# A change to a kernel

A Trainium2 kernel in raw Bass. Each change is traced through the code before it is run; then its result is given, and at the end why.

## The inputs

From the reference program:

~~~python
D_MODEL = 1024
BATCH = 1
SEQ = 1024
DEPTH = 2
D_MIX = D_MODEL
DN_HEADS = 4
DN_DK = 128
DN_DV = 128
DN_CONV = 4
DN_CHUNK = 64
DN_WIDTH = DN_HEADS * DN_DV
DN_KEY_WIDTH = DN_HEADS * DN_DK
GLA_HEADS = 4
GLA_DK = 64
GLA_DV = 128
GLA_GATE_RANK = 16
GLA_TAU = 16.0
GLA_CHUNK = 16
GLA_WIDTH = GLA_HEADS * GLA_DV
GLA_KEY_WIDTH = GLA_HEADS * GLA_DK
IN_SIZES = (DN_KEY_WIDTH, DN_KEY_WIDTH, DN_WIDTH,
            DN_WIDTH,
            DN_HEADS, DN_HEADS,
            GLA_KEY_WIDTH, GLA_KEY_WIDTH, GLA_WIDTH,
            GLA_WIDTH,
            GLA_GATE_RANK)
D_IN_PROJ = 3 * 512 + 512 + 4 + 4 + 256 + 256 + 512 + 512 + 16
DEEPNORM_ALPHA = (2.0 * DEPTH) ** 0.25
DEEPNORM_BETA = (8.0 * DEPTH) ** -0.25
NORM_EPS = 1e-6
GRID_W = 64
N_HEADS = 16
HEAD_DIM = D_MODEL // N_HEADS
NA_ROWS = 8
NA_COLS = 16
NA_QCOLS = NA_COLS
NA_KCOLS = 2 * NA_COLS
GQA_KV_HEADS = 4
GQA_GROUP = N_HEADS // GQA_KV_HEADS
Q_BLOCK = 128
ROPE_THETA = 10000.0
N_GROUPS = 4
TOP_K = 2
def setup_inputs(seed=0):
    out = dict(first_inputs(seed))
    for name, value in second_inputs(seed + 1).items():
        if name != "x":
            out[name + "_2"] = value
    return out
def setup_inputs(seed=0):
    import zlib
    import numpy as np
    out = dict(_drawn_inputs(seed))
    spreads = {}
    factors = {'gla_gate_b': 3.873,
     'dn_norm_g': 7.421,
     'gla_norm_g': 6.919,
     'ada_b_2': 4.082,
     'na_rpb_2': 8.0,
     'gqa_q_norm_2': 33.707,
     'gqa_k_norm_2': 28.215,
     'moe_b_group_2': 8.0,
     'moe_b_expert_2': 6.409}
    for name, (base, spread) in spreads.items():
        noise = np.random.default_rng([zlib.crc32(name.encode()), seed]).standard_normal(out[name].shape)
        drawn = base * np.exp(spread * noise) if base else spread * noise
        out[name] = __import__('jax').numpy.asarray(drawn.astype(out[name].dtype))
    for name, factor in factors.items():
        out[name] = (out[name] * factor).astype(out[name].dtype)
    return out
~~~

## The kernel

This version passes the check below. Parts that the changes do not touch are left out, as marked.

~~~python
import itertools
import numpy as np
import concourse.bass as bass
from concourse import mybir
F32 = mybir.dt.float32
I32 = mybir.dt.int32
ALU = mybir.AluOpType
ACT = mybir.ActivationFunctionType
AX = mybir.AxisListType
P = 128
SEQ = 1024
D = 1024
NT = SEQ // P
NK = D // P
HALF = 512
DEPTH = 2
ALPHA = (2.0 * DEPTH) ** 0.25
NEG = -1e30
NA_ROWS, NA_COLS, NA_KEY_ROWS, NA_KEY_COLS = 8, 16, 12, 32
NA_KEYS = NA_KEY_ROWS * NA_KEY_COLS
DN_HEADS, GLA_HEADS, DN_DK, GLA_DK, GLA_DV, RANK = 4, 4, 128, 64, 128, 16
# ... lines 22 to 60 left out
    for n, first in enumerate((np.maximum(column - 8, 0), column, np.minimum(column + 8, 16))):
        t[:, K_COLS + n * NA_KEY_COLS:K_COLS + (n + 1) * NA_KEY_COLS] = np.where((key >= first) & (key < first + 16), 0, NEG)
    key = i[:, :NA_KEY_ROWS]
    for n, first in enumerate((np.maximum(row - 4, 0), np.minimum(row, 4))):
# ... lines 65 to 75 left out
class Steps:
    def __init__(self, engine, semaphore):
        self.engine, self.semaphore, self.count = engine, semaphore, 0
    def settle(self, instruction):
        self.count += 1
        instruction.then_inc(self.semaphore, 1)
        self.engine.wait_ge(self.semaphore, self.count)
# ... lines 83 to 93 left out
    m.ps = nc.alloc_psum_tensor("ps", [P, 8, HALF], F32)
    m.const = sb("const", [P, K_WIDTH])
    m.x_tok = sb("x_tok", [P, NT, D])
    m.xT = sb("xT", [P, NK, SEQ])
    m.mixT = sb("mixT", [P, NK, SEQ])
    m.work = sb("work", [P, 20 * SEQ])
# ... lines 100 to 114 left out
def more_memory(nc, m):
# ... lines 116 to 121 left out
    m.x_dram = nc.dram_tensor("scratch_x", [SEQ, D], F32, kind="Internal").ap()
    m.one, m.eps6, m.eps5 = sb("one", [P, 1]), sb("eps6", [P, 1]), sb("eps5", [P, 1])
# ... lines 124 to 128 left out
    m.mods = nc.dram_tensor("scratch_mods", [DEPTH, 6 * D], F32, kind="Internal").ap()
# ... lines 130 to 132 left out
    m.index = sb("index", [P, QUARTERS], I32)
# ... lines 134 to 136 left out
    m.spare = sb("spare", [P, 3 * HALF + 2 * HD + 512])
# ... lines 138 to 150 left out
MOD_PAIRS = (0, 1, 2, 3, 4, 6)
BEGUN_OUT, BEGUN_TILES = 6, 4
# ... lines 153 to 158 left out
        for name, bank in DELTA_PIECES if kind == DELTA else GATED_PIECES:
# ... lines 160 to 162 left out
def advance(work, n):
    for _ in range(n):
        next(work, None)
# ... lines 166 to 169 left out
def halves(ap):
    return [ap[:, half * HALF:(half + 1) * HALF] for half in range(2)]
# ... lines 172 to 187 left out
    b.X, b.XT, b.BT, b.T1 = unit[15], unit[16], unit[17:19], unit[19]
    b.wT, b.u, b.vn = b.BT[0], b.T1, b.X
    b.raw, b.kT, b.qT, b.vT = unit[20:23], unit[23], unit[24], unit[25]
# ... lines 191 to 211 left out
    b.S, b.rT = m.state, m.rows[64:64 + RANK, :]
# ... lines 213 to 222 left out
def hybrid_stage(nc, m, l, a):
# ... lines 224 to 241 left out
    x_back, z_silued, c_ready, upper_ready = (s[f"signal_{n}"] for n in range(71, 75))
# ... lines 243 to 257 left out
        bank, n = place[job, name]
# ... lines 259 to 261 left out
        bank, n = place[job, name]
# ... lines 263 to 267 left out
    with nc.Block() as block:
        @block.sync
        def _(sp):
# ... lines 271 to 327 left out
            for job, kind in enumerate(JOBS[1:], 1):
                before = job - 1
                pairs = iter(range(len(MOD_PAIRS) * (job - 2), len(MOD_PAIRS) * (job - 1)) if job >= 2 else ())
# ... lines 331 to 366 left out
        def _(pe):
# ... lines 368 to 506 left out
            def norm_sums(job):
                first = norms_before[job]
# ... lines 509 to 675 left out
            first = prologue(0)
# ... lines 677 to 697 left out
        def _(act):
# ... lines 699 to 791 left out
            def norm_roots(job):
                first = norms_before[job]
# ... lines 794 to 901 left out
            first = prologue(0)
# ... lines 903 to 911 left out
        def _(pool):
            st = Steps(pool, s["pool_step"])
# ... lines 914 to 966 left out
        def _(dve):
            st = Steps(dve, s["dve_step"])
# ... lines 969 to 1043 left out
            def mix(job):
                first, g = norms_before[job], job - DN_HEADS
# ... lines 1046 to 1057 left out
            def modulate(j, slot):
# ... lines 1059 to 1070 left out
            def delta_body(j, work):
# ... lines 1072 to 1095 left out
                for c in range(NT):
                    at = slice(c * P, (c + 1) * P)
                    dve.wait_ge(ws_ready, NT * j + c + 1)
                    dve.tensor_tensor(b.vn[:, at], b.u[:, at], m.ps[:, 2, c % 2 * P:(c % 2 + 1) * P],
                                      ALU.subtract).then_inc(vn_ready, 1)
# ... lines 1101 to 1109 left out
            def gated_body(j, work):
# ... lines 1111 to 1113 left out
                def exponent(n):
                    size = 2 * LEVELS[n]
                    blocks = B.rearrange("p (b n) -> p b n", n=size)
# ... lines 1117 to 1145 left out
                for i in range(n_levels + 1):
# ... lines 1147 to 1154 left out
                    if i == 4:
                        dve.tensor_tensor(chunks(b.k_dec), chunks(B)[:, :, P - 1:P].to_broadcast([P, NT, P]), chunks(B),
                                          ALU.subtract).then_inc(kd_diff, 1)
# ... lines 1158 to 1176 left out
            for n, (t, g) in enumerate(groups):
                if n % 2 == 0:
                    dve.wait_ge(turned_x, n + 1)
                    dve.tensor_copy(m.xT[:, 4 * g:4 * g + 4, t * P:(t + 1) * P], chunks(m.ps[:, n % 6, :])).then_inc(
# ... lines 1181 to 1203 left out
            first = prologue(0)
# ... lines 1205 to 1219 left out
    for dst, src in rows:
        sp.dma_start(dst, src.partition_broadcast(P)).then_inc(semaphore, 16)
def load_out_weights(sp, m, w_out, semaphore):
    for k in range(0, NK, 2):
        sp.dma_start(m.xT[:, k:k + 2, :], w_out[k * P:(k + 2) * P, :].rearrange("(k p) n -> p k n", p=P)).then_inc(
            semaphore, 16)
def out_stage(nc, m, ln_g, ln_b, eps, gate=None, modulate=None, x_store=None, background=None, begun=0):
# ... lines 1227 to 1236 left out
    with nc.Block() as block:
        @block.sync
        def _(sp):
            if gate is not None:
                load_rows(sp, [(gate_row, gate)], gate_loaded)
            load_rows(sp, [(g_row, ln_g), (b_row, ln_b)], rows_loaded)
            if modulate is not None:
                load_rows(sp, [(scale_row, modulate[1]), (shift_row, modulate[0])], shift_loaded)
            if background is not None:
                background(sp)
        @block.tensor
        def _(pe):
            def turn(n):
                pe.wait_ge(h_done if modulate is not None else x_done, n + 1)
                if n:
                    pe.wait_ge(copied, 2 * n)
                src = h[n % 3] if modulate is not None else m.x_tok[:, order[n], :]
                for half in range(2):
                    for k in range(4):
                        last = pe.transpose(m.ps[:, 6 + half, k * P:(k + 1) * P],
                                            src[:, (4 * half + k) * P:(4 * half + k + 1) * P], ident(m))
                    last.then_inc(turned, 1)
            for n, t in enumerate(order):
                if n >= 3:
                    pe.wait_ge(y_taken, n - 2)
                first = 0 if t == 0 else begun if t in part_of else 0
                for half in range(2):
                    for k in range(begun if t < BEGUN_TILES else 0, NK):
                        last = pe.matmul(m.ps[:, 2 * (n % 3) + half, :], m.mixT[:, k, t * P:(t + 1) * P],
                                         m.xT[:, k, half * HALF:(half + 1) * HALF],
                                         start=(k == first), stop=(k == NK - 1))
                last.then_inc(y_ready, 1)
                if n >= 2:
                    turn(n - 2)
            turn(NT - 2)
            turn(NT - 1)
        @block.scalar
        def _(act):
            def copy_out(n):
                t = order[n]
                for half in range(2):
                    act.wait_ge(turned, 2 * n + half + 1)
                    act.copy(m.mixT[:, 4 * half:4 * half + 4, t * P:(t + 1) * P],
                             chunks(m.ps[:, 6 + half, :])).then_inc(copied, 1)
            act.preload_act_table_set("natural_log_exp_and_others")
            for n, t in enumerate(order):
                root = m.cols[:, t:t + 1]
                act.wait_ge(var_ready, n + 1)
                act.activation(root, m.moments[:, t, 1:2], ACT.Ln, bias=eps[:]).then_inc(ln_ready, 1)
                act.wait_ge(ln_ready, n + 1)
                act.activation(root, root, ACT.Exp, scale=-0.5).then_inc(root_ready, 1)
                if n >= 2:
                    copy_out(n - 2)
                if x_store is not None:
                    act.wait_ge(x_done, n + 1)
                    act.dma_start(x_store[t * P:(t + 1) * P, :], m.x_tok[:, t, :]).then_inc(x_stored, 16)
            copy_out(NT - 2)
            copy_out(NT - 1)
            if x_store is not None:
                act.wait_ge(x_stored, 16 * NT)
        @block.vector
        def _(dve):
# ... lines 1299 to 1303 left out
            for n, t in enumerate(order):
# ... lines 1305 to 1327 left out
                dve.scalar_tensor_tensor(x, x, m.moments[:, t, 0:1], g_row, ALU.subtract, ALU.mult).then_inc(centred, 1)
# ... lines 1329 to 1341 left out
    m.xT, m.mixT = m.mixT, m.xT
HD = 64
GRID = 64
def relative_bias(sp, m, a):
# ... lines 1346 to 1351 left out
    zeros = m.work[0:NA_COLS, 14 * SEQ + HALF:14 * SEQ + HALF + 12 * NA_KEY_COLS]
    for first in (0, 244, 248, 252):
        sp.dma_start(m.bias_dram[:, first:first + 4, :, :].rearrange("c r t k -> c (r t k)"), zeros).then_inc(s["stored"], 16)
    with sp.Fori(0, NA_COLS) as i:
        for kind in range(3):
            dst = m.bias_dram[bass.ds((NA_COLS - 1) - i, 1), 4:244, kind, :]
            sp.dma_start(dst.rearrange("a (j p) k -> p (a j) k", p=120),
# ... lines 1359 to 1365 stand in the diff
BIAS_LOADS = 16 * NA_ROWS
MOVES = 16 * 16
OUT_BEGUN = ((0, 0, 6), (0, 1, 7), (1, 0, 2))
def neighbourhood_stage(nc, m, a):
    s = m.sem
    loaded = s["loaded_a"], s["loaded_b"], s["loaded_c"]
    bias_loaded, moved, masked = (s["loaded_d"], s["loaded_e"]), s["prefetched"], s["signal_0"]
# ... lines 1373 to 1379 stand in the diff
    at = [8 * SEQ]
    def take(n):
        at[0] += n
        assert at[0] <= 20 * SEQ
        return m.work[:, at[0] - n:at[0]]
    v_tiles = [take(16 * P).rearrange("p (g b n) -> p g b n", b=HALF_TILES, n=P) for _ in range(2)]
    bias = [take(6 * NA_KEYS).rearrange("p (h r n) -> p h r n", h=2, n=3 * NA_KEY_COLS) for _ in range(2)]
    prob = [[take(NA_KEYS) for _ in range(2)] for _ in range(2)]
    probT = take(2 * NA_KEYS).rearrange("p (h n) -> p h n", h=2)
# ... lines 1389 to 1394 stand in the diff
            def load_weights(j, pair):
                load_columns(sp, w[j], a["na_w_qkv_2"][0], pair * P + (2 - j) * D, P, loaded[j])
            def load_bias(u):
                pair, half = divmod(u, 2)
                for row in range(NA_ROWS):
                    first = 4 + pair * 30 + 7 - 4 * half - row
                    src = m.bias_dram[:, first:first + 30, :, :].rearrange("c (h r) t k -> c h (r t k)", h=2)
                    sp.dma_start(bias[u % 2][row * NA_COLS:(row + 1) * NA_COLS, :, :, :].rearrange("p h r n -> p h (r n)"),
                                 src[:, :, 0:3 * NA_KEYS]).then_inc(bias_loaded[u % 2], 16)
            def move_values(pair):
                tiles = v.rearrange("p (g e n) -> p e g n", e=2, n=P)
                for row in range(4):
                    for b, first in enumerate(NA_FIRST_KEY):
                        src = row % 2 * GRID + first
                        sp.dma_start(v_tiles[pair % 2][row * NA_KEY_COLS:(row + 1) * NA_KEY_COLS, :, b, :],
                                     tiles[src:src + NA_KEY_COLS, row // 2, :, :]).then_inc(moved, 16)
            for j in range(3):
                load_weights(j, 0)
            for pair in range(pairs):
                if pair:
                    sp.wait_ge(biased, 2 * NT * (pair - 1) + NT)
                load_bias(2 * pair)
                sp.wait_ge(projected, PIECES * pair + 2)
                if pair + 1 < pairs:
# ... lines 1419 to 1452 stand in the diff
                        for n in range(4 * NK):
                            t, k = 4 * j + n // NK, n % NK
                            last = pe.matmul(m.ps[:, bank, n // NK * P:(n // NK + 1) * P],
                                             m.xT[:, k, t * P:(t + 1) * P], w[0][:, k, :],
                                             start=(k == 0), stop=(k == NK - 1))
                            if n == 4 * NK - 1:
                                last.then_inc(projected, 1)
                            if n % 4 == 3:
                                yield
            def scores(i):
                pair, t = divmod(i, NT)
# ... lines 1464 to 1471 stand in the diff
                    last = pe.matmul(m.ps[:, head, 0:NA_KEYS].rearrange("p (r c) -> p r c", c=NA_KEY_COLS),
                                     q[pair % 2][d, t * P:(t + 1) * P],
                                     keys[:, 4 * half:4 * half + NA_KEY_ROWS,
                                          NA_FIRST_KEY[b]:NA_FIRST_KEY[b] + NA_KEY_COLS], start=True, stop=True)
                last.then_inc(scored, 1)
            def turn(i):
# ... lines 1478 to 1481 left out
                for head, done in enumerate((turned_a, turned_b)):
# ... lines 1483 to 1485 left out
                    last.then_inc(done, 1)
            def weigh(i):
                pair, t = divmod(i, NT)
                half, tile = divmod(t, HALF_TILES)
                blocks = NA_KEYS // P
# ... lines 1491 to 1502 left out
            def begin_out():
                pe.wait_ge(out_loaded, 16 * (NK // 2))
                for t, half, bank in OUT_BEGUN:
                    for k in range(pairs - 1):
                        pe.matmul(m.ps[:, bank, :], m.mixT[:, k, t * P:(t + 1) * P], m.xT[:, k, half * HALF:(half + 1) * HALF],
# ... lines 1508 to 1512 left out
            for i in range(count):
                pair, t = divmod(i, NT)
                if t == 0:
                    work = project(pair + 1) if pair + 1 < pairs else begin_out()
# ... lines 1517 to 1543 stand in the diff
                    p = prob[i % 2][head]
                    act.activation(p, p, ACT.Exp, bias=top[:, column(i, head)], scale=-1.0,
                                   accum_out=total[:, column(i, head)]).then_inc(exponent, 1)
            for piece in range(PIECES):
                evict(piece)
# ... lines 1549 to 1555 stand in the diff
                    for piece in range(done[0], done[1]):
                        evict(PIECES + piece)
                act.wait_ge(turned_a, i + 1)
                if i:
                    act.wait_ge(weighed, i)
                act.copy(probT[:, 0, :], m.ps[:, 3, 0:NA_KEYS]).then_inc(copied_a, 1)
# ... lines 1562 to 1570 stand in the diff
                tile = bias[u % 2][:, head, :, :]
                masks.settle(dve.scalar_tensor_tensor(tile, tile, -1.0, each_chunk(columns_of, NA_KEY_ROWS),
                                                      ALU.mult, ALU.subtract))
                masks.settle(dve.tensor_tensor(tile, tile, spread(rows, 3 * NA_KEY_COLS), ALU.subtract))
            def add_bias(i):
                pair, t = divmod(i, NT)
                half, b = divmod(t, HALF_TILES)
# ... lines 1578 to 1580 left out
                for head in range(2):
                    by_rows = [ap.rearrange("p (r c) -> p r c", c=NA_KEY_COLS) for ap in
                               (prob[i % 2][head], m.ps[:, head, 0:NA_KEYS])]
                    kind = slice(NA_KIND[b] * NA_KEY_COLS, (NA_KIND[b] + 1) * NA_KEY_COLS)
# ... lines 1585 to 1598 left out
            def finish(i):
                pair, t = divmod(i, NT)
                half, b = divmod(t, HALF_TILES)
                tokens = m.mixT[:, pair, half * HALF:(half + 1) * HALF].rearrange("p (r c) -> p r c", c=GRID)
                dve.wait_ge(weighed, i + 1)
                dve.tensor_copy(tokens[:, :, b * NA_COLS:(b + 1) * NA_COLS],
# ... lines 1605 to 1624 stand in the diff
ROPE_HALF = 16
def rope_table():
    t = np.arange(SEQ, dtype=np.int32)
    pos = np.stack([t // GRID, t % GRID], axis=-1).astype(np.float32)
# ... lines 1629 to 1635 left out
GQA_WIDE, GQA_BEGUN = (GROUP + 2) * HD, NT // 2
def first_bank(piece):
# ... lines 1638 to 1667 left out
def load_group_weights(sp, weights, w, g, semaphores):
    for (dst, col, n), semaphore in zip(((slice(0, 4 * HD), g * 4 * HD, 4 * HD),
                                         (slice(4 * HD, 5 * HD), g * HD + D, HD),
                                         (slice(5 * HD, 6 * HD), g * HD + (D + KV_HEADS * HD), HD)), semaphores):
        load_columns(sp, w[:, :, dst], weights, col, n, semaphore)
def grouped_query_stage(nc, m, a):
    s = m.sem
    loaded, tables = s["loaded_a"], s["loaded_b"]
# ... lines 1676 to 1694 left out
    with nc.Block() as block:
        @block.sync
        def _(sp):
            sp.dma_start(gain_q, a["gqa_q_norm_2"][0].partition_broadcast(P)).then_inc(tables, 16)
            sp.dma_start(gain_k, a["gqa_k_norm_2"][0].partition_broadcast(P)).then_inc(tables, 16)
            sp.dma_start(rope, a["rope"].rearrange("(t p) n -> p t n", p=P)).then_inc(tables, 16)
            for g in range(1, KV_HEADS):
                sp.wait_ge(projected, GQA_PIECES * (g - 1) + NT - GQA_BEGUN)
                load_group_weights(sp, a["gqa_w_qkv_2"][0], w, g, (loaded,) * 3)
            sp.wait_ge(projected, GQA_PIECES * (KV_HEADS - 1) + NT - GQA_BEGUN)
            load_out_weights(sp, m, a["gqa_w_o_2"][0], s["stored"])
            sp.wait_ge(s["stored"], 16 * (NK // 2))
        @block.tensor
        def _(pe):
            def project(g):
                for n in range(GQA_PIECES):
                    piece = piece_number(g, n)
# ... lines 1712 to 1714 left out
                    if bank == 7:
                        pe.wait_ge(evicted, piece)
                    elif piece >= NT:
                        pe.wait_ge(evicted, piece - NT + 1)
                    if n == 0:
                        pe.wait_ge(loaded, 48 * g)
                    if n < NT:
                        for k in range(NK):
                            last = pe.matmul(m.ps[:, bank, 0:WIDE], m.xT[:, k, n * P:(n + 1) * P], w[:, k, :],
                                             start=(k == 0), stop=(k == NK - 1))
                            if k == NK - 1:
                                last.then_inc(projected, 1)
                            if k % 2 == 1:
                                yield
                    else:
# ... lines 1730 to 1737 left out
                        last.then_inc(projected, 1)
                        yield
            def scores(i):
# ... lines 1741 to 1743 left out
                if i == 0:
                    pe.wait_ge(evicted, GQA_EARLY)
                elif i == NT // 2:
                    pe.wait_ge(evicted, GQA_LATE_PIECE + 2)
                elif i % 16 == 0:
                    pe.wait_ge(evicted, GQA_PIECES * (g + 1))
# ... lines 1750 to 1777 left out
            first = project(0)
# ... lines 1779 to 1798 left out
        def _(act):
            def evict(g, n):
                piece = piece_number(g, n)
                if piece >= GQA_BEGUN:
                    act.wait_ge(projected, piece + 1 - GQA_BEGUN)
                if n < NT:
                    act.copy(raw[:, n, :], m.ps[:, first_bank(piece), 0:WIDE]).then_inc(evicted, 1)
                    if n % half_tiles == half_tiles - 1:
                        half = n // half_tiles
                        tiles = slice(half * half_tiles, (half + 1) * half_tiles)
                        act.wait_ge(evicted, GQA_PIECES * g + n + 1)
# ... lines 1810 to 1816 left out
                        else:
                            act.activation(square, raw[:, tiles, 0:n_norm * HD], ACT.Square).then_inc(squared, 1)
                else:
                    half, j = divmod(n - NT, 3) if g else FIRST_TURNS[n - NT]
                    dst = q[g % 2][j] if j < 2 else k2[g % 2]
                    act.copy(dst[:, half * HALF:(half + 1) * HALF], m.ps[:, first_bank(piece), :]).then_inc(evicted, 1)
            def take_root(g, half):
                act.wait_ge(summed, 2 * g + half + 1)
                roots = root_heads[:, :, QUERIES] if (g, half) == (0, 1) else root_heads
                act.activation(roots, roots, ACT.Ln, bias=m.eps6[:], scale=1.0 / HD).then_inc(s["signal_19"], 1)
                act.wait_ge(s["signal_19"], 2 * g + half + 1)
                act.activation(roots, roots, ACT.Exp, scale=-0.5).then_inc(rooted, 1)
            def take_key_root():
                act.wait_ge(k_summed, 1)
                roots = root_heads[:, :, KEY]
                act.activation(roots, roots, ACT.Ln, bias=m.eps6[:], scale=1.0 / HD).then_inc(k_ln, 1)
                act.wait_ge(k_ln, 1)
                act.activation(roots, roots, ACT.Exp, scale=-0.5).then_inc(k_rooted, 1)
            def copy_out(i, head):
# ... lines 1836 to 1838 left out
                act.copy(probT[i % 2][head][0], m.ps[:, 4, :]).then_inc(copied_4, 1)
# ... lines 1840 to 1856 left out
            for i in range(count):
                g, n = divmod(i, 16)
                more = g + 1 < KV_HEADS
                units = sum(sum(units_of(g, before)) for before in range(n))
                done = [pieces_done(units + x) for x in (0, units_of(g, n)[0], sum(units_of(g, n)))]
# ... lines 1862 to 1878 left out
        def rotate(engine, st, g, half, of=slice(0, n_norm)):
# ... lines 1880 to 1882 left out
            engine.wait_ge(k_squared if of == KEY else squared, 1 if of == KEY else 2 * g + half + 1)
            if of != QUERIES:
                engine.tensor_copy(v[g % 2][:, tiles, :], raw[:, tiles, 5 * HD:6 * HD]).then_inc(v_ready, 1)
# ... lines 1886 to 1910 left out
        def _(pool):
            st = Steps(pool, s["pool_step"])
            pool.wait_ge(scaled, 1)
            rotate(pool, st, 0, 1, QUERIES)
            for g in range(1, KV_HEADS):
                for half in range(2):
                    rotate(pool, st, g, half)
        @block.vector
        def _(dve):
# ... lines 1920 to 1946 left out
            st = Steps(dve, s["dve_step"])
# ... lines 1948 to 1980 left out
N_GROUPS, PER_GROUP, N_EXPERTS, D_EXPERT, TOP_K = 4, 8, 32, 512, 2
# ... lines 1982 to 1989 left out
N_BLOCKS = N_FIXED + OVERFLOW
# ... lines 1991 to 2001 left out
def blocks_in_turn():
# ... lines 2003 to 2005 left out
    while wide or middle or narrow:
        ahead = strips - 3 * len(order)
        of = narrow if ahead > 0 and len(narrow) > 1 else wide or middle or narrow if ahead < 0 else middle or wide or narrow
# ... lines 2009 to 2013 left out
    for w, block in enumerate(order):
# ... lines 2015 to 2021 left out
def out_route_stage(nc, m, l, a, ln_g, ln_b, gate, modulate, x_affine=None, begun=()):
# ... lines 2023 to 2029 left out
    early, late, last = (["early", 0], ["late", 0], ["last", 0])
# ... lines 2031 to 2040 left out
    top_g, g_id, first, prob, den = (take(late, NT, 1) for _ in range(5))
    prod, chosen, key = take(late, NT * N_EXPERTS), take(late, NT, PER_GROUP), take(late, NT, PER_GROUP)
    top_e, e_loc, e2 = take(late, NT, 2), take(late, NT, 2), take(late, NT, 1)
    pairs = TOP_K * NT
# ... lines 2045 to 2049 left out
    larger, before = take(late, N_EXPERTS, N_EXPERTS), take(early, N_EXPERTS)
    blocks = take(last, pairs, N_BLOCKS)
# ... lines 2052 to 2066 left out
    with nc.Block() as block:
# ... lines 2068 to 2157 left out
        def _(act):
            def copy_out(t):
                for half in range(2):
                    act.wait_ge(turned, 2 * t + half + 1)
                    act.copy(m.mixT[:, 4 * half:4 * half + 4, t * P:(t + 1) * P],
                             chunks(m.ps[:, 6 + half, :])).then_inc(copied, 1)
            act.preload_act_table_set("natural_log_exp_and_others")
            for t in range(NT):
                root = m.cols[:, t:t + 1]
                act.wait_ge(var_ready, t + 1)
                act.activation(root, m.moments[:, t, 1:2], ACT.Ln, bias=m.eps5[:]).then_inc(ln_ready, 1)
                act.wait_ge(ln_ready, t + 1)
                act.activation(root, root, ACT.Exp, scale=-0.5).then_inc(root_ready, 1)
                if t:
                    copy_out(t - 1)
            copy_out(NT - 1)
            for n, part in enumerate((diff, e2)):
                act.wait_ge(exp_in, n + 1)
                act.activation(part, part, ACT.Exp).then_inc(exp_out, 1)
        @block.gpsimd
        def _(pool):
            pool.iota(tokens_i, pattern=[[P, NT]], base=0, channel_multiplier=1).then_inc(tokens_made, 1)
            pool.wait_ge(slots_ready, 1)
            pool.wait_ge(h_stored, 16 * NT)
            for g in range(strips_of(0)):
                gather_strip(pool, m, experts.x[0][:, g, :], m.slots[:, g, 0:1]).then_inc(gathered, 16)
            pool.wait_ge(gathered, 16 * strips_of(0))
        @block.vector
        def _(dve):
            st = Steps(dve, s["dve_step"])
# ... lines 2188 to 2348 left out
    m.xT, m.mixT = m.mixT, m.xT
# ... lines 2350 to 2364 left out
    here, other, work = (t.rearrange("p a n -> p (a n)") for t in (turned_place[:], other_place[:], m.work[:].unsqueeze(1)))
# ... lines 2366 to 2390 left out
    def strip_sums(bank, rows=slice(0, P)):
# ... lines 2392 to 2430 left out
    def _(act):
        for n in range(n_blocks):
            act.wait_ge(up_ready, n + 1)
            if n >= 2:
                act.wait_ge(h_turned, n - 1)
            act.activation(b.act[n % 2][:, 0:strips[n], :], strip_sums(2 + 2 * (n % 2))[:, 0:strips[n], 0:P], ACT.Silu).then_inc(silued, 1)
# ... lines 2437 to 2475 left out
def experts_stage(nc, m, a, l, gate, ln_rows=(), columns=()):
# ... lines 2477 to 2485 left out
    with nc.Block() as block:
# ... lines 2487 to 2531 left out
        def _(pool):
            def scatter(n):
                pool.wait_ge(y_copied, n + 1)
                at = TURNS[n]
                for g in range(strips_of(at)):
                    scatter_strip(pool, m, b.y[n % 2][:, g, :], m.targets[:, g, at:at + 1]).then_inc(scattered[n % 2], 16)
            ahead = 5
            for n in range(1, N_FIXED):
                if n >= 2:
                    pool.wait_ge(x_turned, n - 1)
                at = TURNS[n]
                for g in range(strips_of(at)):
                    gather_strip(pool, m, b.x[n % 2][:, g, :], m.slots[:, g, at:at + 1]).then_inc(gathered[n % 2], 16)
                if n >= ahead:
                    scatter(n - ahead)
            for n in range(N_FIXED - ahead, N_FIXED):
                scatter(n)
            for n in range(N_FIXED - 2, N_FIXED):
                pool.wait_ge(scattered[n % 2], strips_before(n))
        def loaded(n, part, half):
# ... lines 2552 to 2559 left out
        expert_engines(nc, m, block, b, [strips_of(at) for at in TURNS], WEIGHTS, loaded,
                       lambda n: (gathered[n % 2], strips_before(n)), lambda n: (scattered[n % 2], strips_before(n)))
    end_stage(nc, m)
    overflow_blocks = nc.values_load(m.overflow[0:1, OVERFLOW:OVERFLOW + 1], min_val=0, max_val=OVERFLOW)
    with nc.If(overflow_blocks > 0):
        with nc.Fori(0, OVERFLOW) as o:
            with nc.If(overflow_blocks > o):
                with nc.Block() as block:
                    @block.sync
                    def _(sp):
                        expert = sp.value_load(m.overflow[0:1, bass.ds(o, 1)], min_val=0, max_val=N_EXPERTS - 1)
                        load_expert(sp, m, a, l, b, 0, expert, (gate_up_loaded[0], down_loaded[0]))
                    @block.gpsimd
                    def _(pool):
                        pool.tensor_copy(m.index[:].unsqueeze(2), m.slots[:, :, bass.ds(o + N_FIXED, 1)]).then_inc(s["pool_step"], 1)
                        pool.wait_ge(s["pool_step"], 1)
                        for g in range(QUARTERS):
                            gather_strip(pool, m, b.x[0][:, g, :], m.index[:, g:g + 1]).then_inc(m.pool_dma[l]["gathered_more"], 16)
                        pool.wait_ge(m.pool_dma[l]["gathered_more"], (o + 1) * 16 * QUARTERS)
                        pool.sem_inc(tokens_ready, 1)
                        pool.tensor_copy(m.index[:].unsqueeze(2), m.targets[:, :, bass.ds(o + N_FIXED, 1)]).then_inc(s["pool_step"], 1)
                        pool.wait_ge(s["pool_step"], 2)
                        pool.wait_ge(y_copied, 1)
                        for g in range(QUARTERS):
                            scatter_strip(pool, m, b.y[0][:, g, :], m.index[:, g:g + 1]).then_inc(
                                m.pool_dma[l]["scattered_more"], 16)
                        pool.wait_ge(m.pool_dma[l]["scattered_more"], (o + 1) * 16 * QUARTERS)
# ... lines 2587 to 2592 left out
def combine_stage(nc, m, l, out=None, first_weights=None):
# ... lines 2594 to 2598 left out
    ln_g, ln_b, shift, scale = [m.cols2[:, 8 * n:8 * n + 8] for n in range(4)]
# ... lines 2600 to 2605 left out
    with nc.Block() as block:
        @block.sync
        def _(sp):
            for t in range(NT):
                sp.dma_start(y_both[t], m.y_dram[t * TOP_K * P:(t + 1) * TOP_K * P, :].rearrange(
                    "(p c) d -> p (c d)", c=TOP_K)).then_inc(y_loaded[t], 16)
            if out is None:
                load_group_weights(sp, first_weights, group_buffers(m).w, 0, first_loaded)
                for loaded in first_loaded:
                    sp.wait_ge(loaded, 16)
            if out is not None:
                for t in range(NT):
                    sp.wait_ge(x_done, t + 1)
                    sp.dma_start(out[t * P:(t + 1) * P, :], m.x_tok[:, t, :]).then_inc(out_stored, 16)
                sp.wait_ge(out_stored, 16 * NT)
        @block.tensor
        def _(pe):
            if out is not None:
                return
            w = group_buffers(m).w
            def turn(t):
                pe.wait_ge(normed, t + 1)
                if t >= 2 and t % 2 == 0:
                    pe.wait_ge(copied_a, ACT_TURNED * (t // 2))
                    pe.wait_ge(copied_b, (NK - ACT_TURNED) * (t // 2))
                for k in range(NK):
                    last = pe.transpose(m.ps[:, k // 2, k % 2 * 2 * P + t % 2 * P:k % 2 * 2 * P + (t % 2 + 1) * P],
                                        m.x_tok[:, t, k * P:(k + 1) * P], ident(m))
                last.then_inc(turned, 1)
            def begin_projection(n):
                for loaded in first_loaded:
                    pe.wait_ge(loaded, 16)
                pe.wait_ge(copied_a, ACT_TURNED * (n // 2 + 1))
                pe.wait_ge(copied_b, (NK - ACT_TURNED) * (n // 2 + 1))
                for k in range(NK):
                    pe.matmul(m.ps[:, 4 + n, 0:GQA_WIDE], m.xT[:, k, n * P:(n + 1) * P], w[:, k, :],
                              start=(k == 0), stop=(k == NK - 1))
            for t in range(3):
                turn(t)
            for n in range(GQA_BEGUN):
                begin_projection(n)
                turn(3 + n)
            turn(NT - 1)
# ... lines 2649 to 2652 left out
        def _(act):
# ... lines 2654 to 2660 left out
            def moments(t):
                act.wait_ge(x_mixed, t + 1)
                act.activation(scrap, m.x_tok[:, t, :], ACT.Copy, accum_out=x_sum[:, t:t + 1]).then_inc(x_summed, 1)
# ... lines 2664 to 2688 left out
        def _(dve):
            st = Steps(dve, s["dve_step"])
# ... lines 2691 to 2721 left out
            if out is None:
# ... lines 2723 to 2725 left out
                dve.tensor_tensor(shift, shift, ln_b, ALU.add).then_inc(columns_ready, 1)
# ... lines 2727 to 2746 left out
def program(nc, a, out):
    m = make_memory(nc)
    more_memory(nc, m)
    mods = [[m.mods[l, n * D:(n + 1) * D] for n in range(6)] for l in range(DEPTH)]
    for l in range(DEPTH):
        hybrid_stage(nc, m, l, a)
        if l + 1 < DEPTH:
# ... lines 2754 to 2760 stand in the diff
        else:
            grouped_query_stage(nc, m, a)
        x_affine = (a["ln_g_2"][l - 1, 1], a["ln_b_2"][l - 1, 1]) if l else None
        out_route_stage(nc, m, l, a, a["ln_g_2"][l, 0], a["ln_b_2"][l, 0], mods[l][2], mods[l][3:5], x_affine,
                        begun=OUT_BEGUN if l % 2 == 0 else ())
        ln_rows = a["ln_g_2"][l, 1], a["ln_b_2"][l, 1]
        if l + 1 < DEPTH:
            experts_stage(nc, m, a, l, mods[l][5], columns=(*ln_rows, *mods[l + 1][0:2]))
            combine_stage(nc, m, l, first_weights=a["gqa_w_qkv_2"][0])
        else:
            experts_stage(nc, m, a, l, mods[l][5], ln_rows)
# ... lines 2772 to 2789 left out
~~~

## The check

Each version is built for the chip and then run in the instruction-level simulator with its race detector on. The run must end, and the outputs must be finite and agree with the reference within bounds. A version can fail by a data race, a semaphore race, a deadlock, NaN or inf, wrong values, a read of memory that it has not written, or a refusal by the build. The simulator fills memory that was never written with NaN and refuses most reads of bytes that still belong to an earlier tile.

## Change 1, to the kernel above

~~~diff
--- before.py
+++ after.py
@@ -1359,7 +1359,14 @@
                          rows[:, :, bass.ds(i + (48 - 8 * kind), NA_KEY_COLS)]).then_inc(s["stored"], 16)
     sp.wait_ge(s["stored"], 16 * (3 * NA_COLS + 4))
 NA_STEPS = NT * (D // P)
-PIECES = 6
+PIECES = 9
+UNITS = [(3, 3)] * (NT - 2) + [(3, 2), (2, 1)]
+P1, P6, P2, P5, P7, P3, P4 = range(2, PIECES)
+ACT_READS, DVE_READS = (0, 1, P1, P2), (P6, P5, P7, P3, P4)
+def pieces_after(units):
+    return units // 8 if units < 16 else 2 + (units - 16) // 4
+def block_of(xT, token_half, k_half):
+    return xT[:, k_half * NK // 2:(k_half + 1) * NK // 2, token_half * HALF:(token_half + 1) * HALF]
 HALF_TILES = GRID // NA_COLS
 NA_FIRST_KEY = (0, 8, 24, 32)
 NA_KIND = (0, 1, 1, 2)
@@ -1373,7 +1380,12 @@
     out_loaded = s["stored"]
     (projected, evicted, scored, biased, exponent, inverted, normalised, turned_a, turned_b, copied_a, copied_b,
      weighed, finished) = (s[f"signal_{n}"] for n in range(1, 14))
+    added, x_sums_ready, w_sums_ready, x_back = (s[f"signal_{n}"] for n in range(14, 18))
     pairs, count = D // P, NA_STEPS
+    blocks = [m.spare[:, n * HALF:(n + 1) * HALF].rearrange("p (k n) -> p k n", n=P) for n in range(3)]
+    base = m.spare[:, 3 * HALF:4 * HALF]
+    A11, A12, A21, A22 = (block_of(m.xT, n // 2, n % 2) for n in range(4))
+    S1, S2, S3, S4 = (m.x_tok[:, 2 * n:2 * n + 2, :].rearrange("p a (b n) -> p (a b) n", n=HALF) for n in range(4))
     w = [m.work[:, j * SEQ:(j + 1) * SEQ].rearrange("p (k n) -> p k n", k=NK) for j in range(3)]
     q, kT = ([m.work[:, (3 + 2 * j + n) * SEQ:(4 + 2 * j + n) * SEQ] for n in range(2)] for j in range(2))
     v = m.work[:, 7 * SEQ:8 * SEQ]
@@ -1389,6 +1401,11 @@
     top, total, inverse = m.cols[:, 0:32], m.cols[:, 32:64], m.cols2[:, 0:32]
     def column(i, head):
         return slice(2 * (i % 16) + head, 2 * (i % 16) + head + 1)
+    def done_by(pair, t):
+        units = sum(sum(of) for of in UNITS[:t])
+        return [PIECES * pair + pieces_after(n) for n in (units, units + UNITS[t][0], units + sum(UNITS[t]))]
+    B11, B21, B12, B22 = (w[2 - n // 2][:, n % 2 * NK // 2:(n % 2 + 1) * NK // 2, :] for n in range(4))
+    T1, (T2, T3, T4) = B12, blocks
     with nc.Block() as block:
         @block.sync
         def _(sp):
@@ -1419,34 +1436,50 @@
                     load_weights(0, pair + 1)
                 if pair >= 2:
                     sp.wait_ge(weighed, NT * (pair - 1))
-                sp.wait_ge(evicted, PIECES * pair + 2)
+                sp.wait_ge(evicted, len(ACT_READS) * pair + 2)
                 move_values(pair)
-                sp.wait_ge(projected, PIECES * pair + 4)
-                if pair + 1 < pairs:
-                    load_weights(1, pair + 1)
                 if pair:
                     sp.wait_ge(biased, 2 * NT * pair)
                 load_bias(2 * pair + 1)
-                sp.wait_ge(projected, PIECES * pair + 6)
+                sp.wait_ge(projected, PIECES * (pair + 1))
                 if pair + 1 < pairs:
-                    load_weights(2, pair + 1)
+                    for j in range(1, 3):
+                        load_weights(j, pair + 1)
             load_out_weights(sp, m, a["na_w_o_2"][0], out_loaded)
+            for t in range(NT):
+                sp.dma_start(m.x_tok[:, t, :], m.x_dram[t * P:(t + 1) * P, :]).then_inc(x_back, 16)
             sp.wait_ge(out_loaded, 16 * (NK // 2))
+            sp.wait_ge(x_back, 16 * NT)
         @block.tensor
         def _(pe):
+            factors = {P1: (B11, A11), P2: (B21, A12), P3: (B22, S4), P4: (T4, A22), P5: (T1, S1), P6: (T2, S2), P7: (T3, S3)}
+            def wait_bank(piece):
+                if piece >= 2:
+                    pair, j = divmod(piece - 2, PIECES)
+                    if j in ACT_READS:
+                        pe.wait_ge(evicted, len(ACT_READS) * pair + ACT_READS.index(j) + 1)
+                    else:
+                        pe.wait_ge(added, len(DVE_READS) * pair + DVE_READS.index(j) + 1)
             def project(pair):
                 for j in range(PIECES):
-                    piece, bank = PIECES * pair + j, 6 + j % 2
-                    if piece >= 2:
-                        pe.wait_ge(evicted, piece - 1)
-                    if j % 2 == 0:
-                        pe.wait_ge(loaded[j // 2], 16 * (pair + 1))
+                    piece = PIECES * pair + j
+                    bank = 6 + piece % 2
+                    wait_bank(piece)
+                    if j == 0:
+                        pe.wait_ge(loaded[0], 16 * (pair + 1))
+                    elif j == P1:
+                        pe.wait_ge(loaded[1], 16 * (pair + 1))
+                    elif j == P6:
+                        pe.wait_ge(w_sums_ready, pair + 1)
+                        if pair == 0:
+                            pe.wait_ge(x_sums_ready, 4)
                     if j >= 2:
-                        for k in range(NK):
-                            last = pe.matmul(m.ps[:, bank, :], w[j // 2][:, k, :],
-                                             m.xT[:, k, j % 2 * HALF:(j % 2 + 1) * HALF],
-                                             start=(k == 0), stop=(k == NK - 1))
-                            if k == NK - 1:
+                        of_w, of_x = factors[j]
+                        for k in range(NK // 2):
+                            last = pe.matmul(m.ps[:, bank, :], of_w[:, k, :], of_x[:, k, :],
+                                             start=(k == 0 and j not in (P2, P3, P4)),
+                                             stop=(k == NK // 2 - 1), skip_group_check=j in (P2, P3, P4))
+                            if k == NK // 2 - 1:
                                 last.then_inc(projected, 1)
                             yield
                     else:
@@ -1464,8 +1497,11 @@
                 half, b = divmod(t, HALF_TILES)
                 if i:
                     pe.wait_ge(biased, 2 * i)
-                if b == 0:
-                    pe.wait_ge(evicted, PIECES * pair + 5 + half)
+                if t == 0:
+                    pe.wait_ge(evicted, len(ACT_READS) * (pair + 1))
+                    pe.wait_ge(added, len(DVE_READS) * pair + 4)
+                elif t == HALF_TILES:
+                    pe.wait_ge(added, len(DVE_READS) * (pair + 1))
                 for head in range(2):
                     d = slice(64 * head, 64 * head + 64)
                     keys = kT[pair % 2][d, :].rearrange("p (r c) -> p r c", c=GRID)
@@ -1517,27 +1553,30 @@
                 if i + 1 < count:
                     scores(i + 1)
                 if pair + 1 < pairs or t >= 3:
-                    advance(work, 3 if pair + 1 < pairs else 2)
+                    advance(work, UNITS[t][0] if pair + 1 < pairs else 2)
                 turn(i)
                 if pair + 1 < pairs or t >= 3:
-                    advance(work, 3 if t < NT - 1 else 4)
+                    advance(work, UNITS[t][1] if pair + 1 < pairs else 3 if t < NT - 1 else 4)
                 weigh(i)
         @block.scalar
         def _(act):
             def evict(piece):
                 pair, j = divmod(piece, PIECES)
-                half = slice(j % 2 * HALF, (j % 2 + 1) * HALF)
-                src = m.ps[:, 6 + j % 2, :]
+                if j not in ACT_READS:
+                    return
+                src = m.ps[:, 6 + piece % 2, :]
                 if j == 0 and pair:
                     act.wait_ge(moved, MOVES * pair)
                 act.wait_ge(projected, piece + 1)
                 if j < 2:
-                    act.copy(v[:, half], src).then_inc(evicted, 1)
-                elif j < 4:
-                    act.copy(kT[pair % 2][:, half], src).then_inc(evicted, 1)
+                    act.copy(v[:, j * HALF:(j + 1) * HALF], src).then_inc(evicted, 1)
+                elif j == P1:
+                    if pair:
+                        act.wait_ge(added, len(DVE_READS) * pair)
+                    act.copy(base, src).then_inc(evicted, 1)
                 else:
-                    act.mul(q[pair % 2][:, half].rearrange("p (b r c) -> p r b c", b=HALF_TILES, c=NA_COLS),
-                            src.rearrange("p (r b c) -> p r b c", b=HALF_TILES, c=NA_COLS), -HD ** -0.5).then_inc(evicted, 1)
+                    act.copy(q[pair % 2][:, 0:HALF].rearrange("p (b r c) -> p r b c", b=HALF_TILES, c=NA_COLS),
+                             src.rearrange("p (r b c) -> p r b c", b=HALF_TILES, c=NA_COLS)).then_inc(evicted, 1)
             def exp(i):
                 for head in range(2):
                     act.wait_ge(biased, 2 * i + head + 1)
@@ -1549,7 +1588,7 @@
             exp(0)
             for i in range(count):
                 pair, t = divmod(i, NT)
-                done = [PIECES * pair + (6 * t + n) // 8 for n in (0, 3, 6)]
+                done = done_by(pair, t)
                 if i + 1 < count:
                     exp(i + 1)
                 if pair + 1 < pairs:
@@ -1562,9 +1601,43 @@
                 if pair + 1 < pairs:
                     for piece in range(done[1], done[2]):
                         evict(PIECES + piece)
+        @block.gpsimd
+        def _(pool):
+            st = Steps(pool, s["pool_step"])
+            for pair in range(pairs):
+                for j in range(1, 3):
+                    pool.wait_ge(loaded[j], 16 * (pair + 1))
+                st.settle(pool.tensor_scalar(w[2], w[2], -HD ** -0.5, None, ALU.mult))
+                st.settle(pool.tensor_tensor(T3, B22, B12, ALU.subtract))
+                st.settle(pool.tensor_tensor(T1, B12, B11, ALU.subtract))
+                st.settle(pool.tensor_tensor(T2, B22, T1, ALU.subtract))
+                pool.tensor_tensor(T4, B21, T2, ALU.subtract).then_inc(w_sums_ready, 1)
         @block.vector
         def _(dve):
             masks = Steps(dve, masked)
+            def add(piece):
+                pair, j = divmod(piece, PIECES)
+                if j not in DVE_READS:
+                    return
+                first = len(DVE_READS) * pair
+                src = m.ps[:, 6 + piece % 2, :]
+                low, high = halves(kT[pair % 2])
+                dve.wait_ge(projected, piece + 1)
+                if j == P6:
+                    dve.wait_ge(evicted, len(ACT_READS) * pair + 3)
+                    dve.tensor_tensor(base, base, src, ALU.add).then_inc(added, 1)
+                elif j == P5:
+                    dve.wait_ge(added, first + 1)
+                    dve.tensor_tensor(high, base, src, ALU.add).then_inc(added, 1)
+                elif j == P7:
+                    dve.wait_ge(added, first + 2)
+                    dve.tensor_tensor(high, high, src, ALU.add).then_inc(added, 1)
+                elif j == P3:
+                    dve.tensor_tensor(low, base, src, ALU.add).then_inc(added, 1)
+                else:
+                    dve.tensor_tensor(q[pair % 2][:, HALF:].rearrange("p (b r c) -> p r b c", b=HALF_TILES, c=NA_COLS),
+                                      *(ap.rearrange("p (r b c) -> p r b c", b=HALF_TILES, c=NA_COLS) for ap in (base, src)),
+                                      ALU.add).then_inc(added, 1)
             columns_of = m.const[:, K_COLS:K_COLS + 3 * NA_KEY_COLS]
             def mask(u, head):
                 rows = m.const[:, K_ROWS + u % 2 * NA_KEY_ROWS:K_ROWS + (u % 2 + 1) * NA_KEY_ROWS]
@@ -1605,20 +1678,36 @@
                                 m.ps[:, 5, 0:P].rearrange("p (r c) -> p r c", c=NA_COLS)).then_inc(finished, 1)
             def wait_bias(u):
                 dve.wait_ge(bias_loaded[u % 2], BIAS_LOADS * (u // 2 + 1))
+            dve.tensor_tensor(S1, A21, A22, ALU.add).then_inc(x_sums_ready, 1)
+            dve.wait_ge(x_sums_ready, 1)
+            dve.tensor_tensor(S2, S1, A11, ALU.subtract).then_inc(x_sums_ready, 1)
+            dve.tensor_tensor(S3, A11, A21, ALU.subtract).then_inc(x_sums_ready, 1)
+            dve.wait_ge(x_sums_ready, 2)
+            dve.tensor_tensor(S4, A12, S2, ALU.subtract).then_inc(x_sums_ready, 1)
             wait_bias(0)
             mask(0, 0)
             mask(0, 1)
+            for piece in range(PIECES):
+                add(piece)
             add_bias(0)
             normalise(0)
             for i in range(count):
                 u, b = divmod(i, HALF_TILES)
+                pair, t = divmod(i, NT)
+                done = done_by(pair, t)
                 if i + 1 < count:
                     add_bias(i + 1)
                     normalise(i + 1)
                 if u + 1 < 2 * pairs and b in (1, 2):
                     wait_bias(u + 1)
                     mask(u + 1, b - 1)
+                if pair + 1 < pairs:
+                    for piece in range(done[0], done[1]):
+                        add(PIECES + piece)
                 copy_out(i)
+                if pair + 1 < pairs:
+                    for piece in range(done[1], done[2]):
+                        add(PIECES + piece)
                 finish(i)
     end_stage(nc, m)
 KV_HEADS, GROUP = 4, 4
@@ -2754,7 +2843,7 @@
             out_stage(nc, m, a["ln_g"][l], a["ln_b"][l], m.eps6, x_store=m.x_dram, begun=BEGUN_OUT,
                       background=lambda sp: relative_bias(sp, m, a))
         else:
-            out_stage(nc, m, a["ln_g"][l], a["ln_b"][l], m.eps6, modulate=mods[0][0:2], begun=BEGUN_OUT)
+            out_stage(nc, m, a["ln_g"][l], a["ln_b"][l], m.eps6, modulate=mods[0][0:2], x_store=m.x_dram, begun=BEGUN_OUT)
     for l in range(DEPTH):
         if l % 2 == 0:
             neighbourhood_stage(nc, m, a)
~~~

### Trace

1. Hunks in order.
 - Constants: PIECES 6→9; UNITS, P1..P7 numbering, ACT_READS, DVE_READS, pieces_after, block_of.
 - Stage names: semaphores signal_14..17; three blocks and `base` in m.spare; A-views of xT; S1..S4 in m.x_tok; done_by; B-views of w[1], w[2]; T1 aliasing B12.
 - Sync: waits on `projected`/`evicted` recounted, w[1] and w[2] reloaded together, x_tok reloaded from x_dram.
 - Tensor: factors, wait_bank, new waits, four-step products in banks 6/7.
 - scores: new waits on `evicted` and `added`.
 - Tensor loop: UNITS advances.
 - Scalar: evicts only v, P1, P2; schedule by done_by.
 - GpSimd: new program scaling w[2] and forming T1..T4.
 - Vector: add(), S sums, adds in the loop.
 - program: x_store=m.x_dram for the first out_stage.

2. Algebra. `w[2 - n // 2]` puts n=0,1 in w[2] and n=2,3 in w[1]. load_weights uses column `(2 - j) * D`, and the old evict sent w[1] to kT and w[2] to q. So B11, B21 are the query weights' two k halves, and B12, B22 are the key weights'. A11, A12 are tokens 0-511; A21, A22 are tokens 512-1023. T1=B12-B11, T2=B22-T1, T3=B22-B12, T4=B21-T2. This is Winograd's form with T4 negated, so P4 is added rather than subtracted.

3. Banks, pair 0: P1 is j=2 (bank 6), P6 j=3 (7), P2 j=4 (6), P5 j=5 (7), P7 j=6 (6), P3 j=7 (7), P4 j=8 (6). P2, P3 and P4 have no start, so each adds to what its bank holds: P1+P2, P5+P3, P7+P4. The adds give base=P1+P6, high=base+P5+P7 (keys, second half), low=base+P5+P3 (keys, first half), and q's second half=base+P7+P4. All four quadrants come out right. With PIECES odd, the parity flips every pair, and reads and writes both use `6 + piece % 2`. wait_bank holds each piece for the reader of piece-2: P2 waits `evicted` 3, which is P1's copy. Banks are closed.

4. Unit counts. A V piece has 32 matmuls with a yield every 4, so 8 units; two give 16. Seven products of 4 give 28; total 44. UNITS sums to 6·6+5+3=44, and pieces_after(44)=2+28//4=9. At t=0 done is 0,0,0; at t=3 the units are 18,21,24, so pieces 2,3,4; at t=7 they are 41,43,44, so 8,8,9. The count fits the generator.

5. Do scores see complete operands? At t==0 the waits are `evicted` 4·(pair+1), which covers q's first half, and `added` 5·pair+4, which covers P6, P5, P7, P3, so both key halves. At t==4, `added` 5·(pair+1) covers q's second half. The P1 eviction of the next pair waits `added` 5·pair before overwriting base. These hold.

6. GpSimd input and weights reuse. Pool waits loaded[1] and loaded[2], then `pool.tensor_scalar(w[2], w[2], -HD ** -0.5, ...)` rewrites w[2] in place, and T1 overwrites B12 in w[1]. T3 reads B12 earlier, and st.settle waits between them. For the next pair, loads follow `projected` PIECES*(pair+1), so all products have finished reading T1..T4. All operands are SBUF, so GpSimd's bar on PSUM is not touched.

7. Which waits stand before each product? P6 waits w_sums_ready, and for pair 0 also x_sums_ready 4. P6 precedes P2, P5, P7, P3, P4 in the stream, so those inherit both waits. P1 stands before P6, at j=2. Its wait is `elif j == P1: pe.wait_ge(loaded[1], 16 * (pair + 1))`, and its factors are `(B11, A11)`. Is B11 in w[1]? By step 2 it is `w[2][:, 0:4, :]`. So P1 reads w[2] after waiting only for the load of w[1].

8. Could another line order it? TensorE's earlier waits are loaded[0] and wait_bank on piece 0 (`evicted` 1). Neither ACT's V eviction nor the V projection depends on loaded[2] or on Pool. The Trainium skill says DMAs through one engine are not ordered, and that only the completed semaphore shows a transfer has landed, so loaded[1] proves nothing about loaded[2]. w_sums_ready, the only signal that follows the scaling, is waited for at j=3.

9. Two writers are therefore unordered with P1's reads: the DMA into w[2], and Pool's in-place scaling of w[2]. In pair 0, Pool starts once loaded[1] and loaded[2] reach 16, while TensorE is projecting V. Pair 1 repeats it at 32. The scaling also decides the value: P1 must use the scaled B11, since P2 uses scaled B21 and T1 was formed from scaled B11. A P1 that reads early would be eight times too large and of wrong sign, so wrong numbers are the consequence on some schedules.

10. Remaining places. S1..S4 occupy x_tok; out_stage's `act.wait_ge(x_stored, 16 * NT)` completes the save first, and the reload follows the last `projected`, with x_back awaited at the end. The S chain: S2 waits count 1, S4 waits count 2 for S2, and TensorE waits 4. P6's add waits `evicted` 4·pair+3, the base copy. No cycle appears: Pool waits only for loads, and TensorE for Pool and the readers. Any other users of the m.spare allocation in this stage would be on left-out lines.

11. Weighing. Arithmetic, banks and counts close. The missing order between P1's read of w[2] and both the loaded[2] DMA and the Pool scaling is present in every pair, whatever the timing. A race detector should meet it before any output is compared, so a data race is the forecast; wrong values would be second.

Verdict before the run: it fails with a data race (chance of passing: 4 in 100).

### Result

The version failed with a data race.

~~~text
RaceCondition: Single-core race (core 0)
READ(sb_work) without proper synchronization with prior op WRITE(sb_work) that updates loaded_c to 16, but this READ only waited on loaded_c >= 0 since its last clear or decrement (272 increments before that are not counted). The prior op is SDMA packets on HWDGE queue of SP (qSPDynamicHW) engines 0,1,2,3,4,5,6,7,8,9,10,11,12,13,14,15 (#315 on engine 0).
Prior Instruction I-10308 :  SP DMACopy out=[dt.float32@sb_work_set+2048:[[20480, 128], [128, 8], [1, 128]]] in=[dt.float32@na_w_qkv_2_set:[[3072, 128], [393216, 8], [1, 128]]] queue=qSPDynamicHW mode=Copy oob_is_err=True cce_op=AluOpType.bypass single_packet=False ant_dge_precooked=True  update:S[loaded_c]+=16
Current Instruction I-10713 :  PE Matmult wait:S[loaded_b]>=16 out=[dt.float32@ps_set+3072:[[4096, 128], [1, 512]]] in=[dt.float32@sb_xT_set:[[8192, 128], [1, 512]], dt.float32@sb_work_set+2048:[[20480, 128], [1, 128]]] start_tensor_calc=True stop_tensor_calc=False tile_size=(128, 128) tile_position=(0, 0) 
~~~

## Trying a fix

Steps 7 to 9 found this. I-10713 is P1's matmul: it reads sb_work+2048, which is B11 in w[2], after waiting loaded_b>=16, the load of w[1]. I-10308 is the DMA of w[2], counted by loaded_c, for which it waited only >=0.

~~~diff
--- before.py
+++ after.py
@@ -1469,9 +1469,7 @@
                         pe.wait_ge(loaded[0], 16 * (pair + 1))
                     elif j == P1:
-                        pe.wait_ge(loaded[1], 16 * (pair + 1))
-                    elif j == P6:
                         pe.wait_ge(w_sums_ready, pair + 1)
-                        if pair == 0:
-                            pe.wait_ge(x_sums_ready, 4)
+                    elif j == P6 and pair == 0:
+                        pe.wait_ge(x_sums_ready, 4)
                     if j >= 2:
                         of_w, of_x = factors[j]
~~~

Pool raises w_sums_ready after waiting for loaded_b and loaded_c and settling its scaling, so P1 now follows both writers of w[2], and the later products inherit that order. Pool waits only for loads, which need the previous pair's projected count, so no cycle appears. The count stays one per pair. The remaining risk is a fault that the early stop hid, likely in left-out users of m.spare or in the first out_stage's new x_store. Chance of passing: 85 in 100.

The patched version passed the check.

The patch cures the race by one wait and clears the simulator's check; it was not run on a chip. It orders more than needed: P1 reads no T block, yet waits through `T4`. "Pool waits only for loads" is false: `st.settle` also waits for `pool_step`, which Pool's own instructions raise, so no cycle follows from it. "The first out_stage's new x_store" is false: it stands in the `else` call. The forecast's left-out `m.spare` users were a guess.

## Why change 1 failed

The rule comes from the Trainium skill's DMA page and the code: the full count of a load's own completion semaphore shows that it has landed, and the count of a load issued before it shows nothing about it. Before the change, `loaded[j // 2]` stood before products that read `w[j // 2]`, so semaphore and buffer matched, and no engine rewrote the weights. A chip could be harmed too: the skill says that DMAs are not ordered against one another, and nothing held P1 back for that pair's scaling.

The trace in hindsight. Step 7 decided it by resolving `B11` to its buffer; step 8's finding and step 9's two writers hold. The run that failed showed the DMA race in pair 0. The scaling race and the repeat in pair 1 are read from the code, and no run tested them alone.

Step 8 is false in "the only signal that follows the scaling": `st.settle` attaches an increment of `pool_step` to the scaling itself. TensorE does not wait for it in the printed lines, so the finding stands. Step 1 is false in "for the first out_stage": the diff adds `x_store=m.x_dram` to the call in the `else` branch, which serves the last hybrid layer, and the first call already had it. Step 10 is false in "Pool waits only for loads", for the reason given after the fix. Step 9's factor of eight holds only for a read that comes after the load and before the scaling; an earlier read would take what the buffer held before. The forecast rests on none of these.

The recounts of 44 units, the pieces 2,3,4 at t=3 and 8,8,9 at t=7, and the bank parity hold. The patched version's pass, with those lines kept, bears out the algebra and the accumulation in the simulator.

To carry over. When a rewrite gives matmul operands new names over reused weight buffers, resolve each name to its buffer and check that the waits before its first read cover that buffer's load and every in-place rewrite whose result the read needs.
